# A change to a kernel

A Trainium2 kernel in Tile. Each change is traced through the code before it is run; then its result is given, and at the end why.

## The inputs

From the reference program:

~~~python
D_MODEL = 2048
BATCH = 1
SEQ = 256
DEPTH = 1
DEC_BATCH = 1
DEC_SEQ = 32
PAST_LEN = 128
CHUNK = 64
Q_BLOCK = 128
N_MEM = 256
EPS = 1e-6
NEG_INF = -1e30
GLA_HEADS = 4
GLA_DK = 128
GLA_DV = 256
GLA_GATE_RANK = 16
GLA_GATE_NORM = 16.0
DIFF_HEADS = 4
DIFF_DH = 64
DIFF_DV = 128
MEM_HEADS = 4
MEM_DH = 128
REL_BUCKETS = 32
REL_MAX_DIST = 128
D_FF = 5504
GLA_QK = GLA_HEADS * GLA_DK
GLA_V = GLA_HEADS * GLA_DV
DIFF_QK = DIFF_HEADS * 2 * DIFF_DH
DIFF_V = DIFF_HEADS * DIFF_DV
MEM_W = MEM_HEADS * MEM_DH
MIX_WIDTH = GLA_V + DIFF_V + MEM_W
SPLITS = (GLA_QK, GLA_QK, GLA_V, GLA_V, GLA_GATE_RANK, DIFF_QK, DIFF_QK, DIFF_V, MEM_W)
IN_WIDTH = GLA_QK * 2 + GLA_V * 2 + GLA_GATE_RANK + DIFF_QK * 2 + DIFF_V + MEM_W
kernel_name = 'hybrid_gla_diffattn_memory_macaron_step'
_first_inputs = setup_inputs
_narrow_inputs = setup_inputs
~~~

The reference program's inputs, by name, type and shape:

~~~text
x_prompt: float32 [1, 256, 2048]
x_sample: float32 [1, 32, 2048]
mem_prompt: float32 [1, 256, 2048]
cache_diff_k: float32 [1, 1, 128, 4, 128]
cache_diff_v: float32 [1, 1, 128, 4, 128]
state_gla: float32 [1, 1, 4, 128, 256]
cache_mem_k: float32 [1, 1, 256, 4, 128]
cache_mem_v: float32 [1, 1, 256, 4, 128]
rel_bias_table: float32 [32, 4]
norm_ffn1: float32 [1, 2048]
w_ffn1_in: float32 [1, 2048, 11008]
w_ffn1_out: float32 [1, 5504, 2048]
norm_mix: float32 [1, 2048]
w_in: float32 [1, 2048, 5136]
w_gla_g2: float32 [1, 16, 512]
b_gla_g: float32 [1, 512]
gla_out_norm: float32 [1, 256]
diff_q_norm: float32 [1, 64]
diff_k_norm: float32 [1, 64]
diff_lambda: float32 [1, 4, 64]
diff_out_norm: float32 [1, 128]
mem_norm: float32 [1, 2048]
w_mem_kv: float32 [1, 2048, 1024]
mem_q_norm: float32 [1, 128]
mem_k_norm: float32 [1, 128]
w_o: float32 [1, 2048, 2048]
norm_ffn2: float32 [1, 2048]
w_ffn2_in: float32 [1, 2048, 11008]
w_ffn2_out: float32 [1, 5504, 2048]
norm_final: float32 [1, 2048]
~~~

## The kernel

This version passes the check below. Parts that the changes do not touch are left out, as marked.

~~~python
import math
from collections import deque
from contextlib import ExitStack
import concourse.bass as bass
import concourse.tile as tile
from concourse import mybir
from concourse.masks import make_identity
from concourse._compat import with_exitstack
F32 = mybir.dt.float32
F32R = mybir.dt.float32r
I32 = mybir.dt.int32
AF = mybir.ActivationFunctionType
ALU = mybir.AluOpType
AX = mybir.AxisListType
PSUM = bass.MemoryType.PSUM
DRAM = bass.MemoryType.DRAM
P = 128
NT = 288
D = 2048
KB = 16
NF = 43
EPS = 1e-6
NEG = -1e30
LAM0 = 0.8 - 0.6 * math.exp(-0.0)
TT = ((0, 128), (128, 128), (256, 32))
ACT_SET = "natural_log_exp_and_others"
C_GQ, C_GK, C_GV, C_GR, C_GLR, C_DQ, C_DK, C_DV, C_MQ = 0, 512, 1024, 2048, 3072, 3088, 3600, 4112, 4624
G_MEM, G_F1, G_MQ, G_MIX, G_F2, G_FIN, G_BG, G_GO, G_DO, G_DQ, G_N = 0, 16, 32, 33, 49, 65, 81, 85, 87, 88, 89
AHEAD = 3
# ... lines 30 to 38 left out
):
    nc = tc.nc
    pe, dve, act, sp = nc.tensor, nc.vector, nc.scalar, nc.sync
    def pool(name, bufs=1, **kw):
        return ctx.enter_context(tc.tile_pool(name=name, bufs=bufs, **kw))
    const = pool("const")
    wsp = pool("wsp", 3)
    wrp = pool("wrp", 4)
    c4p = pool("c4p", 6)
    sqp = pool("sqp", 2)
# ... lines 49 to 51 left out
    ps2 = pool("ps2", 1, space=PSUM)
    dram = pool("dram", 1, space=DRAM)
    def c4(name):
        return c4p.tile([P, 1024], F32, tag="c4", name=name)
    def s1(name):
        return ps1.tile([P, 512], F32, tag="s1", name=name)
    def s2(name):
        return ps2.tile([P, 2, 512], F32, tag="s2", name=name)
    def sm(name):
        return smp.tile([P, 32], F32, tag="sm", name=name)
    def sq2(name):
        return sqp.tile([P, 2, NT], F32, tag="sq", name=name)
    def mm(out, lhsT, rhs, start=True, stop=True):
        pe.matmul(out, lhsT, rhs, start=start, stop=stop)
    def tr(out, in_):
        k = in_.shape[0]
        pe.transpose(out, in_, ident[:k, :k])
    def tt(out, a, b, op):
        dve.tensor_tensor(out, a, b, op=op)
    def mul(out, a, b):
        dve.tensor_tensor(out, a, b, op=ALU.mult)
    def ts(out, a, s):
        dve.tensor_scalar(out, a, s, None, op0=ALU.mult)
    def stt(out, a, s, b, op0, op1):
        dve.scalar_tensor_tensor(out, a, s, b, op0=op0, op1=op1)
    def split(hi, lo, src):
        act.copy(hi, src)
        tt(lo, src, hi.bitcast(F32), ALU.subtract)
    def gscale(out, src, g):
        act.activation(out, src, AF.Copy, scale=g)
    def gsplit(hi, lo, src, g):
        gscale(hi, src, g)
        stt(lo, src, g, hi.bitcast(F32), ALU.mult, ALU.subtract)
    def exp_tables():
        act.preload_act_table_set(ACT_SET)
    chunks = []
    def add_group(w, r0, nks, cols, nc_):
        for nk in nks:
            chunks.append((w, r0, nk, cols, nc_))
            r0 += nk * P
    HALVES = ((0, 22), (22, 43))
    def kparts(n):
        return [4] * (n // 4) + ([n % 4] if n % 4 else [])
    def add_ffn(wi, wo):
        F = NF * P
# ... lines 97 to 108 left out
    MIX = [(k, c, g) for k, c, n in (("dq", C_DQ, 2), ("dk", C_DK, 2), ("mq", C_MQ, 2), ("dv", C_DV, 2),
# ... lines 110 to 125 left out
    def load_chunk(i):
        w, r0, nk, cols, nc_ = chunks[i]
        t = wsp.tile([P, 1024], F32, tag="ws", name=f"ws{i}")
        n = nc_ * len(cols)
        v = t[:, :nk * n].rearrange("p (k c) -> p k c", c=n)
        for j, c0 in enumerate(cols):
            sp.dma_start(v[:, :, j * nc_:(j + 1) * nc_],
                         w[r0:r0 + nk * P, c0:c0 + nc_].rearrange("(k p) c -> p k c", p=P))
        staged[i] = t
    def split_chunk(i):
        w, r0, nk, cols, nc_ = chunks[i]
        n = nc_ * len(cols)
        t = staged.pop(i)
        wh = wrp.tile([P, 1024], F32R, tag="wh", name=f"wh{i}")
        wl = wrp.tile([P, 1024], F32R, tag="wl", name=f"wl{i}")
        split(wh[:, :n * nk], wl[:, :n * nk], t[:, :n * nk])
        halved[i] = tuple(a[:, :nk * n].rearrange("p (k c) -> p k c", c=n) for a in (wh, wl))
    def loads_to(i):
        while nxt[0] <= min(i, len(chunks) - 1):
            load_chunk(nxt[0])
            nxt[0] += 1
    def splits_to(i):
        while nxt[1] <= min(i, len(chunks) - 1):
            split_chunk(nxt[1])
            nxt[1] += 1
    def consume():
        i = nxt[2]
        nxt[2] += 1
        a = AHEAD if i >= 6 else 2
        splits_to(i + a)
        loads_to(i + a + 3)
        return chunks[i][2], halved.pop(i)
    class Thread:
        def __init__(self, lag):
            self.q, self.lag, self.ready = deque(), lag, 0
        def add(self, fn, mark=None, lag=None, delay=1, after=None):
            if not self.q:
                self.ready = max(self.ready, nxt[2] + delay)
            self.q.append((fn, mark, self.lag if lag is None else lag, after))
        def can(self):
            return self.q and self.ready <= nxt[2] and (self.q[0][3] is None or self.q[0][3] in done)
        def step(self):
            fn, mark, lag, after = self.q.popleft()
            if after:
                need(after)
            fn()
            self.ready = nxt[2] + lag
            if mark:
                done.add(mark)
        def pipe(self, steps, n, mark=None, lags=None):
            rounds = n + max(age for st in steps for _, age in st)
            for r in range(rounds):
                for k, st in enumerate(steps):
                    todo = [(fn, r - age) for fn, age in st if 0 <= r - age < n]
                    if todo:
                        self.add(lambda todo=todo: [fn(i) for fn, i in todo], lag=lags[k] if lags else None)
            if mark:
                self.add(lambda: None, mark)
    done = set()
    t_main, t_mem, t_diff, t_gla = threads = [Thread(1), Thread(2), Thread(2), Thread(2)]
    def side(most=2):
        for t in threads:
            if most and t.can():
                t.step()
                most -= 1
    def need(mark):
        while mark not in done:
            t = next(t for t in threads if any(x[1] == mark for x in t.q))
            t.step()
    def gemm(nchunk, xs, nblk=2):
        ps = psm.tile([P, 2, 512], F32, tag="m", name=f"m{nxt[2]}")
        k = 0
        for ci in range(nchunk):
            nk, (wh, wl) = consume()
            for part in range(2):
                for b in range(nblk):
                    cs = slice(b * P, (b + 1) * P)
                    o = ps[:, b, :NT]
                    for j in range(nk):
                        xh, xl = xs(k + j)
                        if part == 0:
                            mm(o, wh[:, j, cs], xh, ci == 0 and j == 0, False)
                            mm(o, wh[:, j, cs], xl, False, False)
                        else:
                            mm(o, wl[:, j, cs], xh, False, ci == nchunk - 1 and j == nk - 1)
            k += nk
            if ci < nchunk - 1:
                side()
        return ps
    fstack = [None]
    def open_ffn():
        st = ExitStack()
        fstack[0] = (st, st.enter_context(tc.tile_pool(name=f"h{nxt[2]}", bufs=1)),
                     st.enter_context(tc.tile_pool(name=f"ft{nxt[2]}", bufs=1)))
    def close_ffn():
        fstack[0][0].close()
    open_ffn()
    ft = fstack[0][2]
    gmem = ft.tile([16, P], F32, name="gmem")
    sp.dma_start(gmem, mem_norm.rearrange("o (r c) -> (o r) c", c=P))
    mems = {}
    def load_mem(j, parts=1):
        t = mems[j] = c4(f"mem{j}").rearrange("p (m c) -> p m c", c=512)
        src = mem_prompt[0, :, j * 512:(j + 1) * 512].rearrange("(m p) c -> p m c", p=P)
        n = 512 // parts
        for k in range(parts):
            cs = slice(k * n, (k + 1) * n)
            sp.dma_start(t[:, :, cs], src[:, :, cs])
            if parts > 1:
                loads_to(k)
    load_mem(0, 2)
    load_mem(1)
    loads_to(2)
    xtiles = {}
    def load_x(half, t):
        t0, n = TT[t]
        a = c4(f"x{half}{t}")
        src = x_prompt[0, t0:t0 + n] if t < 2 else x_sample[0]
        sp.dma_start(a[:n, :], src[:, half * 1024:(half + 1) * 1024])
        xtiles[half, t] = a
    garow = ft.tile([17, P], F32, name="garow")
    exp_tables()
    ident = const.tile([P, P], F32, name="ident")
    make_identity(nc, ident)
    ones = const.tile([P, P], F32, name="ones")
    dve.memset(ones, 1.0)
    x_res = const.tile([P, KB, NT], F32, name="x_res")
    uh = const.tile([P, KB, NT], F32R, name="uh")
    ul = const.tile([P, KB, NT], F32R, name="ul")
    acc = const.tile([P, 2, NT], F32, name="acc")
    G = const.tile([P, G_N], F32, name="G")
    dkc = const.tile([P, 4, P], F32, name="dkc")
    dvc = const.tile([P, 512], F32, name="dvc")
    Bx = const.tile([P, 4, 384], F32, name="Bx")
    Bs = const.tile([P, 160], F32, name="Bs")
    lam = const.tile([P, 1], F32, name="lam")
    mkn = ft.tile([P, P], F32, name="mkn")
    gdk = const.tile([P, 64], F32, name="gdk")
    mats = const.tile([P, 544], F32, name="mats")
    bones, tri, smask = mats[:, 0:128], mats[:, 128:256], mats[:, 256:544]
    bcols = bones.rearrange("p (b c) -> p b c", c=64)[:, :, 0]
    def gcol(i):
        return G[:, i:i + 1]
    def rsq(out, src, n, rows=P, scale=1.0):
        w = src.shape[1]
        v, r, t = (sm(f"rs{k}")[:rows, :w] for k in range(3))
        dve.tensor_scalar(v, src, 1.0 / n, EPS, op0=ALU.mult, op1=ALU.add)
        act.activation(r, v, AF.Ln)
        act.activation(r, r, AF.Exp, scale=-0.5)
        mul(t, v, r)
        stt(t, t, -0.5 * scale, r, ALU.mult, ALU.mult)
        stt(out, t, 1.5 * scale, r, ALU.add, ALU.mult)
    T3 = (0, 128, 160)
    def tok_sums(ps, blocks):
        for t, t0 in enumerate(T3):
            for j, b in enumerate(blocks):
                mm(ps[:, t:t + 1], b[:, t0:t0 + P], ones[:, 0:1], j == 0, j == len(blocks) - 1)
    def diags(r, d):
        d = d.rearrange("p (t c) -> p t c", c=P)
        for t in range(3):
            ts(d[:, t, :], ident, r[:, t:t + 1])
        return d
    def tok_spread(ps, diag):
        for t, t0 in enumerate(T3):
            mm(ps[:, t0:t0 + P], ones, diag[:, t, :])
    fresh = [True]
    def prep_sq(i):
        if fresh[0]:
            act.activation(acc, x_res[:, 2 * i:2 * i + 2, :], AF.Square)
            fresh[0] = False
        else:
            sq = sq2("sq")
            act.activation(sq, x_res[:, 2 * i:2 * i + 2, :], AF.Square)
            tt(acc, acc, sq, ALU.add)
    def prep_u(i, g0):
        for b in (2 * i, 2 * i + 1):
            gsplit(uh[:, b, :], ul[:, b, :], x_res[:, b, :], gcol(g0 + b))
    Rt = {}
    def later_R(name, tables=True):
        st = {}
        def a():
            if tables:
                exp_tables()
            ps = s1(f"ss_{name}")
            tok_sums(ps, [acc[:, 0, :], acc[:, 1, :]])
            st["r"] = sm(f"r_{name}")
            rsq(st["r"][:, 0:3], ps[:, 0:3], float(D))
            fresh[0] = True
            st["dg"] = diags(st["r"], sq2("dg").rearrange("p a c -> p (a c)")[:, :384])
        def b():
            ps = s1(f"sp_{name}")
            tok_spread(ps, st["dg"])
            R = const.tile([P, NT], F32, tag="R", name=f"R_{name}")
            act.copy(R, ps[:, :NT])
            Rt[0] = R
        t_main.add(a, lag=2)
        t_main.add(b, f"R_{name}")
    def Rb(n):
        return Rt[0].unsqueeze(1).to_broadcast([P, n, NT])
    hp = fstack[0][1]
    mTh = hp.tile([P, 22, NT], F32R, tag="hh", name="mTh").rearrange("p a t -> p (a t)")[:, :4096]
    mTl = hp.tile([P, 22, NT], F32R, tag="hl", name="mTl").rearrange("p a t -> p (a t)")[:, :4096]
    mTh = mTh.rearrange("p (k m) -> p k m", m=256)
    mTl = mTl.rearrange("p (k m) -> p k m", m=256)
    mss = sm("mss")
    mrs = sm("mrs")
    pt = s1("gT")
    tr(pt[:, :16], gmem)
    act.copy(G[:, :16], pt[:, :16])
    def mem_piece(i):
        j, q = divmod(i, 2)
        pv = s1(f"mt{i}").rearrange("p (k m) -> p k m", m=256)
        for k in range(2):
            for m in range(2):
                tr(pv[:, k, m * P:(m + 1) * P], mems[j][:, m, (2 * q + k) * P:(2 * q + k + 1) * P])
        for k in range(2):
            kb = 2 * i + k
            gsplit(mTh[:, kb, :], mTl[:, kb, :], pv[:, k, :], gcol(G_MEM + kb))
    def mem_squares(j):
        for m in range(2):
            act.activation(mems[j][:, m, :], mems[j][:, m, :], AF.Square, accum_out=mss[:, 4 * m + j:4 * m + j + 1])
    def gains_a():
        pt = s1("gT")
        tr(pt[:, :17], garow)
        act.copy(G[:, 16:33], pt[:, :17])
    def x_step(i):
        half, o = divmod(i, 4)
        ps = s2(f"xt{i}")
        for b in range(2):
            for t, (t0, n) in enumerate(TT):
                c = (2 * o + b) * P
                tr(ps[:, b, t0:t0 + n], xtiles[half, t][:n, c:c + P])
        act.copy(x_res[:, 2 * i:2 * i + 2, :], ps[:, :, :NT])
        prep_u(i, G_F1)
        prep_sq(i)
    mkT_p, mv_p = {}, {}
    def mem_group(g):
        ps = psm.tile([P, 2, 512], F32, tag="m", name=f"mm{g}")
        if g == 0:
            mem_piece(0)
            splits_to(0)
            loads_to(3)
            load_mem(2)
            mem_piece(1)
            splits_to(1)
            loads_to(4)
        for ci in range(8):
            nk, (wh, wl) = consume()
            for part in range(2):
                for m in range(2):
                    ms = slice(m * P, (m + 1) * P)
                    for j in range(nk):
                        k = 2 * ci + j
                        if part == 0:
                            mm(ps[:, m, :], mTh[:, k, ms], wh[:, j, :], k == 0, False)
                            mm(ps[:, m, :], mTl[:, k, ms], wh[:, j, :], False, False)
                        else:
                            mm(ps[:, m, :], mTh[:, k, ms], wl[:, j, :], False, k == 15)
            if g == 0:
                if ci < 6:
                    mem_piece(ci + 2)
                if ci % 2 == 0:
                    mem_squares(ci // 2)
                if ci == 0:
                    load_mem(3)
                for c, h, t in ((1, 0, 0), (2, 0, 1), (2, 0, 2), (3, 1, 0), (5, 1, 1), (6, 1, 2)):
                    if c == ci:
                        load_x(h, t)
                if ci == 3:
                    sp.dma_start(garow[0:16, :], norm_ffn1.rearrange("o (r c) -> (o r) c", c=P))
                    sp.dma_start(garow[16:17, :], mem_q_norm)
                if ci == 6:
                    t_main.add(gains_a)
                    for i in range(8):
                        t_main.add(lambda i=i: x_step(i), f"x{i}")
            if ci < 7:
                side()
        return ps
    def view(name):
        return c4(name).rearrange("p (m c) -> p m c", c=512)
    psk = mem_group(0)
    km = ft.tile([P, 2, 512], F32, tag="km", name="km")
    ks = sm("ks")
    km8 = km.rearrange("p m (h d) -> p (m h) d", d=P)
    def km_0():
        sp.dma_start(mkn, mem_k_norm.partition_broadcast(P))
        dve.reduce_sum(mrs[:, 0:2], mss[:, 0:8].rearrange("p (m j) -> p m j", j=4), axis=AX.X)
        rsq(mrs[:, 2:4], mrs[:, 0:2], float(D))
        for m in range(2):
            ts(km[:, m, :], psk[:, m, :], mrs[:, 2 + m:3 + m])
    def km_a():
        s = ft.tile([P, 2, 512], F32, tag="kq", name="kq")
        act.activation(s, km, AF.Square)
        dve.reduce_sum(ks[:, 0:8], s.rearrange("p m (h d) -> p (m h) d", d=P), axis=AX.X)
        rsq(ks[:, 8:16], ks[:, 0:8], 128.0)
    def km_b():
        for j in range(8):
            stt(km8[:, j, :], km8[:, j, :], ks[:, 8 + j:9 + j], mkn, ALU.mult, ALU.mult)
        sp.dma_start(mem_k_prompt[0, 0].rearrange("(m p) h d -> p m (h d)", p=P), km)
    def km_c():
        mkT_p[0] = c4("mkT_p").rearrange("p (h m) -> p h m", m=256)
        for g in range(2):
            pv = s1(f"mkt{g}").rearrange("p (h m) -> p h m", m=256)
            for h in range(2):
                for m in range(2):
                    tr(pv[:, h, m * P:(m + 1) * P], km8[:, 4 * m + 2 * g + h, :])
            gscale(mkT_p[0][:, 2 * g:2 * g + 2, :], pv, gcol(G_MQ))
    side()
    t_mem.add(km_0, delay=4)
    t_mem.add(km_a)
    psv = mem_group(1)
    mv_p = view("mv_p")
    def mv_0():
        for m in range(2):
            ts(mv_p[:, m, :], psv[:, m, :], mrs[:, 2 + m:3 + m])
    def mv_1():
        sp.dma_start(mem_v_prompt[0, 0].rearrange("(m p) h d -> p m (h d)", p=P), mv_p)
    need("x7")
    mv_0()
    for f in (km_b, km_c, mv_1):
        t_mem.add(f, delay=6)
    later_R("ffn1", tables=False)
    side()
    S = {}
    def lam_a():
        ld = S["ld"] = sq2("ld").rearrange("p a c -> p (a c)")[:, :256]
        sp.dma_start(ld, diff_lambda[0].rearrange("a d -> (a d)").unsqueeze(0).partition_broadcast(P))
        sp.dma_start(gdk, diff_k_norm.partition_broadcast(P))
        sp.dma_start(mats, c_mats[:, 128:672])
    def lam_b():
        l4 = S.pop("ld").rearrange("p (a b d) -> p a b d", a=2, b=2)
        pr = sq2("pr").rearrange("p a c -> p (a c)")[:, :128].rearrange("p (a d) -> p a d", d=64)
        mul(pr, l4[:, :, 0, :], l4[:, :, 1, :])
        lt = S["lt"] = sm("lt")
        dve.reduce_sum(lt[:, 0:2], pr, axis=AX.X)
        act.activation(lt[:, 2:4], lt[:, 0:2], AF.Exp)
        stt(lam, lt[:, 2:3], LAM0, lt[:, 3:4], ALU.add, ALU.subtract)
    def gains_b():
        a = S["grow"] = c4("grow")[:, :P]
        for r, n, src in ((G_MIX, 16, norm_mix), (G_F2, 16, norm_ffn2), (G_FIN, 16, norm_final), (G_BG, 4, b_gla_g),
                          (G_GO, 2, gla_out_norm), (G_DO, 1, diff_out_norm)):
            sp.dma_start(a[r - 33:r - 33 + n, :], src.rearrange("o (r c) -> (o r) c", c=P))
        for c in range(2):
            sp.dma_start(a[G_DQ - 33:G_DQ - 32, c * 64:(c + 1) * 64], diff_q_norm)
    def gains_c():
        pt = s1("gT")
        n = G_N - 33
        tr(pt[:, :n], S.pop("grow")[:n, :])
        act.copy(G[:, 33:], pt[:, :n])
        ts(gcol(G_DO), gcol(G_DO), 1.0 - LAM0)
    def mks_a():
        S["mks"] = view("mks")
        sp.dma_start(S["mks"], cache_mem_k[0, 0].rearrange("(m p) h d -> p m (h d)", p=P))
        S["mv_s"] = view("mv_s")
        sp.dma_start(S["mv_s"], cache_mem_v[0, 0].rearrange("(m p) h d -> p m (h d)", p=P))
    def mks_b(g):
        if g == 0:
            S["mkT_s"] = c4("mkT_s").rearrange("p (h m) -> p h m", m=256)
        pv = s1(f"mks{g}").rearrange("p (h m) -> p h m", m=256)
        for h in range(2):
            for m in range(2):
                tr(pv[:, h, m * P:(m + 1) * P], S["mks"][:, m, (2 * g + h) * P:(2 * g + h + 1) * P])
        gscale(S["mkT_s"][:, 2 * g:2 * g + 2, :], pv, gcol(G_MQ))
    def dks_a():
        S["dks"] = c4("dks")
        sp.dma_start(S["dks"][:, :512], cache_diff_k[0, 0].rearrange("p h d -> p (h d)"))
        sp.dma_start(dvc, cache_diff_v[0, 0].rearrange("p h d -> p (h d)"))
    def dks_b():
        pt_ = s1("dkst")
        for h in range(4):
            tr(pt_[:, h * P:(h + 1) * P], S["dks"][:, h * P:(h + 1) * P])
        gscale(dkc.rearrange("p h k -> p (h k)"), pt_, gcol(G_DQ))
    bias_d = dram.tile([4, 384], F32, name="bias_d")
    def bias_a():
        a = S["oh"] = c4("oh")
        sp.dma_start(a[:32, :384], c_onehot)
        sp.dma_start(a[:32, 384:388], rel_bias_table)
        sp.dma_start(a[:, 800:928], c_mats[:, 0:128])
    def bias_b():
        a = S["oh"]
        ps = s1("brow")
        mm(ps[:4, :384], a[:32, 384:388], a[:32, :384])
        act.copy(a[:4, 400:784], ps[:4, :384])
    def bias_c():
        sp.dma_start(bias_d, S["oh"][:4, 400:784])
    def bias_d_():
        a = S["hank"] = c4("hank").rearrange("p (h c) -> p h c", c=256)
        sp.dma_start(a, bass.AP(bias_d.tensor, bias_d.offset, [[1, P], [384, 4], [1, 256]]))
    def bias_e(g):
        pv = s1(f"bt{g}").rearrange("p (h c) -> p h c", c=256)
        for h in range(2):
            mm(pv[:, h, :], S["oh"][:, 800:928], S["hank"][:, 2 * g + h, :])
        act.copy(Bx[:, 2 * g:2 * g + 2, 128:384], pv)
    def bias_f():
        for h in range(4):
            sp.dma_start(Bs[32 * h:32 * h + 32, :], Bx[0:32, h, 128:288])
    def bias_g():
        dve.memset(Bx[0:64, :, 320:384], NEG)
        dve.tensor_copy(Bx[:, :, 0:128], Bx[:, :, 256:384])
    def wg2_a():
        S["wg2"] = c4("wg2")[:16, :512]
        sp.dma_start(S["wg2"], w_gla_g2[0])
    def s0_a():
        a = S["s0"] = c4("s0_s").rearrange("p (h e) -> p h e", e=256)
        sp.dma_start(a, state_gla[0, 0].rearrange("h d e -> d h e"))
    for f in (lam_a, lam_b, gains_b, gains_c, mks_a, lambda: mks_b(0), lambda: mks_b(1), dks_a, dks_b, bias_a, bias_b, bias_c, bias_d_,
              lambda: bias_e(0), lambda: bias_e(1), bias_f, bias_g):
        t_mem.add(f, lag=4)
    t_mem.add(wg2_a)
    t_mem.add(s0_a, "prep")
    def ffn(tag, mark, g_next, final=False):
        hp, fp = fstack[0][1], fstack[0][2]
        def ft(nm, bufs):
            return fp.tile([P, 2, NT], F32, tag=nm, bufs=bufs, name=f"{nm}_{tag}")
        def u(k):
            return uh[:, k, :], ul[:, k, :]
        for half, (a, b) in enumerate(HALVES):
            hh = hp.tile([P, 22, NT], F32R, tag="hh", name=f"hh{tag}{half}")
            hl = hp.tile([P, 22, NT], F32R, tag="hl", name=f"hl{tag}{half}")
            f = a
            while f < b:
# ... lines 547 to 565 left out
                if f == NF:
                    exp_tables()
                side()
            for g in range(8):
                ps = gemm(len(kparts(b - a)), lambda k: (hh[:, k, :], hl[:, k, :]))
                xs = x_res[:, 2 * g:2 * g + 2, :]
                if final and half == 1 and g == 7:
# ... lines 573 to 590 left out
    t4p = mstack.enter_context(tc.tile_pool(name="t4p", bufs=8))
    mxp = mstack.enter_context(tc.tile_pool(name="mxp", bufs=1))
    tlp = mstack.enter_context(tc.tile_pool(name="tlp", bufs=2))
    ttp = mstack.enter_context(tc.tile_pool(name="ttp", bufs=3))
    def t4(name, dt=F32):
        return t4p.tile([P, 4, NT], dt, tag="t4", name=name)
    def tL(name):
        return tlp.tile([P, 768], F32, tag="tL", name=name)
    def tT(name):
        return ttp.tile([P, 512], F32, tag="tT", name=name)
    cdh = mxp.tile([P, 8, NT], F32R, name="cdh")
    cdl = mxp.tile([P, 8, NT], F32R, name="cdl")
    aTs = [mxp.tile([P, NT], F32, name=f"aT{i}") for i in range(2)]
    for a in aTs:
        dve.memset(a, 0.0)
    dec = mxp.tile([P, 4, 5], F32, name="dec")
    junk = mxp.tile([P, P], F32, name="junk")
    glr = mxp.tile([16, NT], F32, name="glr")
    rsm = mxp.tile([P, 9], F32, name="rsm")
    rsd = mxp.tile([P, 18], F32, name="rsd")
    osum = mxp.tile([P, 18], F32, name="osum")
    M = {}
    MS = 128 ** -0.5
    def head_sums(thread, key, rhs, n, w, out, scale):
        st = {}
        def a(g):
            if g == 0:
                st["sq"] = {}
            sq = st["sq"][g] = sq2("hsq")
            act.activation(sq, M[key][:, 2 * g:2 * g + 2, :], AF.Square)
        def b():
            ps = s1(f"hs_{key}")
            for g in range(2):
                for j in range(2):
                    h = 2 * g + j
                    for t in range(2):
                        c = (t * 4 + h) * w
                        mm(ps[:, c:c + w], st["sq"][g][:, j, t * P:(t + 1) * P], rhs)
                    mm(ps[32 * h:32 * h + 32, 8 * w:9 * w], st["sq"][g][:, j, 256:288], rhs)
            rsq(out, ps[:, 0:9 * w], n, scale=scale)
        thread.add(lambda: (a(0), a(1)))
        thread.add(b)
    def mem_a(i):
        st = M["mem", i] = {}
        q = M["mq"]
        ps = s2("msc")
        if i < 4:
            for b in range(2):
                mm(ps[:, b, :256], q[:, i, b * P:(b + 1) * P], mkT_p[0][:, i, :])
            st["s"], st["rs"] = ps[:, :, :256], rsm[:, 0:8].rearrange("p (t h) -> p t h", h=4)[:, :, i]
        else:
            for h in range(4):
                mm(ps[32 * h:32 * h + 32, 0, :256], q[:, h, 256:288], S["mkT_s"][:, h, :])
            st["s"], st["rs"] = ps[:, 0:1, :256], rsm[:, 8:9]
    def mem_e(i):
        st = M["mem", i]
        sv, rs = st["s"], st["rs"]
        n = sv.shape[1]
        p = st["p"] = tT("mp")[:, :256 * n].rearrange("p (a m) -> p a m", m=256)
        m = st["m"] = sm("mx")
        dve.reduce_max(m[:, 0:n], sv, axis=AX.X)
        stt(m[:, 2:2 + n], m[:, 0:n], -1.0, rs, ALU.mult, ALU.mult)
        for q in range(n):
            act.activation(p[:, q, :], sv[:, q, :], AF.Exp, bias=m[:, 2 + q:3 + q], scale=rs[:, q:q + 1],
                           accum_out=m[:, 4 + q:5 + q])
    def mem_n(i):
        st = M["mem", i]
        m, p = st["m"], st["p"]
        n = p.shape[1]
        dve.reciprocal(m[:, 6:6 + n], m[:, 4:4 + n])
        for q in range(n):
            ts(p[:, q, :], p[:, q, :], m[:, 6 + q:7 + q])
    def mem_b(i):
        st = M["mem", i]
        n = 2 if i < 4 else 1
        pt_ = s1("mpT")[:, :256 * n]
        pv = pt_.rearrange("p (b q) -> p b q", b=2)
        for mb in range(2):
            for b in range(n):
                tr(pv[:, mb, b * P:(b + 1) * P], st["p"][:, b, mb * P:(mb + 1) * P])
        pT = tT("mpTs")[:, :256 * n]
        act.copy(pT, pt_)
        st["pT"] = pT.rearrange("p (b q) -> p b q", b=2)
    def mem_c(i):
        pT = M.pop(("mem", i))["pT"]
        ps = s1("mo")
# ... lines 677 to 686 left out
    DS = 64 ** -0.5
    def dk_a(t):
        t0, n = TT[t]
        st = M["dkt", t] = {}
        ps = st["ps"] = s1("dkt")
        for h in range(4):
            tr(ps[:n, h * P:(h + 1) * P], M["dk"][:, h, t0:t0 + n])
        sq = tT("dkq")
# ... lines 695 to 702 left out
    def dk_b(t):
        t0, n = TT[t]
        o = M.pop(("dkt", t))["o"]
        dst = diff_k_prompt[0, 0, t0:t0 + n] if t < 2 else diff_k_sample[0, 0]
        sp.dma_start(dst.rearrange("p h d -> p (h d)"), o[:n, :])
        pv = s1("dkb").rearrange("p (h k) -> p h k", k=P)
        for h in range(4):
            tr(pv[:, h, :n], o[:n, h * P:(h + 1) * P])
        gscale(M["dk"][:, :, t0:t0 + n], pv[:, :, :n], gcol(G_DQ))
    def dv_a(t):
        t0, n = TT[t]
        if t == 0:
            M["dvt"] = mxp.tile([P, 3, 512], F32, tag="tk", name="dvt")
        ps = s1("dvt")
        for h in range(4):
            tr(ps[:n, h * P:(h + 1) * P], M["dv"][:, h, t0:t0 + n])
        act.copy(M["dvt"][:n, t, :], ps[:n, :])
    def dv_out():
        sp.dma_start(diff_v_prompt[0, 0].rearrange("(t p) h d -> p t (h d)", p=P), M["dvt"][:, 0:2, :])
        sp.dma_start(diff_v_sample[0, 0].rearrange("p h d -> p (h d)"), M["dvt"][:32, 2, :])
    SEG_P, SEG_S = ((0, 128), (128, 384)), ((0, 160),)
    def diff_a(i):
        st = M["diff", i] = {}
        q, k = M["dq"], M["dk"]
        ps = st["s"] = s2("dsc")
# ... lines 728 to 737 left out
    def diff_s(i):
        st = M["diff", i]
        ps = st["s"]
        L = st["L"] = tL("dL")[:, :768 if i < 4 else 320].rearrange("p (c k) -> p c k", c=2)
# ... lines 742 to 752 left out
    def diff_e(i):
        st = M["diff", i]
        L, m, segs = st["L"], st["m"], SEG_P if i < 4 else SEG_S
        ns = len(segs)
        for j, (c0, c1) in enumerate(segs):
            for c in range(2):
                k = c * ns + j
                act.activation(L[:, c, c0:c1], L[:, c, c0:c1], AF.Exp, bias=m[:, 4 + k:5 + k],
                               accum_out=m[:, 8 + k:9 + k])
    def diff_n(i):
        st = M["diff", i]
        L, m, segs = st["L"], st["m"], SEG_P if i < 4 else SEG_S
        ns = len(segs)
        dve.reciprocal(m[:, 12:12 + 2 * ns], m[:, 8:8 + 2 * ns])
        ts(m[:, 12 + ns:12 + 2 * ns], m[:, 12 + ns:12 + 2 * ns], lam[:, 0:1])
        for j, (c0, c1) in enumerate(segs):
            ts(L[:, 1, c0:c1], L[:, 1, c0:c1], m[:, 12 + ns + j:13 + ns + j])
            stt(L[:, 0, c0:c1], L[:, 0, c0:c1], m[:, 12 + j:13 + j], L[:, 1, c0:c1], ALU.mult, ALU.subtract)
    def diff_b(i):
        st = M["diff", i]
# ... lines 773 to 788 left out
        ps = s1("do").rearrange("p (t d) -> p t d", d=P)
# ... lines 790 to 808 left out
    def od_a():
        od = M["od"]
        rsq(osum[:, 9:18], osum[:, 0:9], 128.0)
        mul(od, od, osum[:, 9:18].unsqueeze(2).to_broadcast([P, 9, P]))
    def od_b(g):
        od = M["od"]
        ps = s1("odt")
# ... lines 816 to 825 left out
    def gla_z(hp_):
        if hp_ == 0:
            M["GB"] = t4("GB")
        ps = s2("gz")
        for j in range(2):
            h = 2 * hp_ + j
            mm(ps[:, j, :NT], S["wg2"][:, h * P:(h + 1) * P], glr)
        for j in range(2):
            h = 2 * hp_ + j
            dve.tensor_scalar(M["GB"][:, h, :], ps[:, j, :NT], gcol(G_BG + h), None, op0=ALU.add)
    def gla_g1():
        s, gb = t4("S"), M["GB"]
        M["S"] = s
        act.activation(s, gb, AF.Abs)
        act.activation(s, s, AF.Exp, scale=-1.0)
    def gla_g2():
        s, gb = M["S"], M["GB"]
        act.activation(s, s, AF.Ln, bias=1.0)
        stt(gb, gb, 0.0, s, ALU.min, ALU.subtract)
    def gla_g3():
        s, gb = M["S"], M["GB"]
        for h in range(4):
            dve.tensor_tensor_scan(s[:, h, :], smask, gb[:, h, :], 0.0, op0=ALU.mult, op1=ALU.add)
        act.activation(gb, s, AF.Exp, scale=1.0 / 16.0)
    def gla_g4():
        gb = M["GB"]
        dve.tensor_copy(dec[:, :, 0:4], gb[:, :, 0:256].rearrange("p h (c t) -> p h c t", t=64)[:, :, :, 63])
        dve.tensor_copy(dec[:, :, 4:5], gb[:, :, 287:288])
    def gla_k1(g):
        s = M["S"][:, 2 * g:2 * g + 2, :]
        e = M["E3", g] = sq2("E3")
        for h in range(2):
            b = s[:, h, 0:256].rearrange("p (c t) -> p c t", t=64)
            tt(e[:, h, 0:256].rearrange("p (c t) -> p c t", t=64),
               b[:, :, 63:64].to_broadcast([P, 4, 64]), b, ALU.subtract)
        tt(e[:, :, 256:288], s[:, :, 287:288].to_broadcast([P, 2, 32]), s[:, :, 256:288], ALU.subtract)
        act.activation(e, e, AF.Exp, scale=1.0 / 16.0)
        act.activation(s, s, AF.Exp, scale=-1.0 / 16.0)
    def gla_k2(g):
        s, k = M["S"][:, 2 * g:2 * g + 2, :], M["gk"][:, 2 * g:2 * g + 2, :]
        mul(s, s, k)
        mul(k, k, M.pop(("E3", g)))
    def gla_kdt(t):
        t0, n = TT[t]
        if t == 0:
            M["kdt"] = mxp.tile([P, 3, 512], F32, tag="tk", name="kdt")
        ps = s1("kdt")
        for h in range(4):
            tr(ps[:n, h * P:(h + 1) * P], M["gk"][:, h, t0:t0 + n])
        act.copy(M["kdt"][:n, t, :], ps[:n, :])
    def gla_v(h):
        raw = M.pop(("gv", h))
        hs = slice(h * 256, (h + 1) * 256)
        ps = s1("gvt")
        for t in range(2):
            for b in range(2):
                tr(ps[:, t * 256 + b * P:t * 256 + (b + 1) * P], raw[:, b, t * P:(t + 1) * P])
        for t in range(2):
            act.copy(M["gvt"][t][:, hs], ps[:, t * 256:(t + 1) * 256])
        ps = s1("gvts")
        for b in range(2):
            tr(ps[:32, b * P:(b + 1) * P], raw[:, b, 256:288])
        act.copy(M["gvt"][2][:32, hs], ps[:32, :256])
    def gla_A(h):
        ke, qe = M["S"], M["GB"]
        ps = s1("gA")
        for t, (t0, n) in enumerate(TT):
            mm(ps[:n, t0:t0 + n], ke[:, h, t0:t0 + n], qe[:, h, t0:t0 + n])
        aT = aTs[h % 2]
        for t in range(2):
# ... lines 896 to 903 left out
        st = M["st", h] = c4("st").rearrange("p (c e) -> p c e", e=256)
        act.copy(st[:, 0, :], pe_[:, 0:256])
        act.copy(st[:, 2, :], pe_[:, 256:512])
    def gla_B(h):
        st = M["st", h]
# ... lines 909 to 914 left out
        mm(pS[:, :256], kdt[0:32, 2, h * P:(h + 1) * P], gvt[2][0:32, h * 256:(h + 1) * 256])
        stt(st[:, 1, :], st[:, 0, :], dec[:, h, 1:2], po[:, 0:256], ALU.mult, ALU.add)
        stt(st[:, 2, :], st[:, 1, :], dec[:, h, 2:3], st[:, 2, :], ALU.mult, ALU.add)
        stt(st[:, 3, :], st[:, 2, :], dec[:, h, 3:4], po[:, 256:512], ALU.mult, ALU.add)
        ss = M["ss", h] = tT("gss")
        stt(ss[:, :256], S["s0"][:, h, :], dec[:, h, 4:5], pS[:, :256], ALU.mult, ALU.add)
    def gla_C(h):
        st = M.pop(("st", h))
        aT, qe, gvt, s0 = aTs[h % 2], M["GB"], M["gvt"], S["s0"]
        sp.dma_start(gla_state_prompt[0, 0, h], st[:, 3, :])
        sp.dma_start(gla_state_sample[0, 0, h], M.pop(("ss", h))[:, :256])
        ps = s2("go")
        for b in range(2):
            vs = slice(h * 256 + b * P, h * 256 + (b + 1) * P)
            es = slice(b * P, (b + 1) * P)
            mm(ps[:, b, 0:128], gvt[0][:, vs], aT[:, 0:128], True, False)
            mm(ps[:, b, 64:128], st[:, 0, es], qe[:, h, 64:128], False, True)
            mm(ps[:, b, 128:256], gvt[1][:, vs], aT[:, 128:256], True, False)
            mm(ps[:, b, 128:192], st[:, 1, es], qe[:, h, 128:192], False, False)
            mm(ps[:, b, 192:256], st[:, 2, es], qe[:, h, 192:256], False, True)
            mm(ps[:, b, 256:288], gvt[2][0:32, vs], aT[0:32, 256:288], True, False)
            mm(ps[:, b, 256:288], s0[:, h, es], qe[:, h, 256:288], False, True)
        if h % 2 == 0:
            M["O", h // 2] = t4("O")
        O = M["O", h // 2][:, 2 * (h % 2):2 * (h % 2) + 2, :]
        dve.tensor_copy(O, ps[:, :, :NT])
        sq = M["gsq", h] = sq2("gsq")
        act.activation(sq, O, AF.Square)
    def silu_r():
        for r in M["sgr"]:
            act.activation(r, r, AF.Silu)
        exp_tables()
    def gla_D(h):
        sq = M.pop(("gsq", h))
        ps = s1("gn")
        tok_sums(ps, [sq[:, 0, :], sq[:, 1, :]])
        O = M["O", h // 2][:, 2 * (h % 2):2 * (h % 2) + 2, :]
        mul(O, O, M["sgr"][h // 2][:, 2 * (h % 2):2 * (h % 2) + 2, :])
        r = sm("gr")
        rsq(r[:, 0:3], ps[:, 0:3], 256.0)
        M["gdg", h] = diags(r, tT("gdg")[:, :384])
    def gla_E(h):
        ps = s1("gsp")
        tok_spread(ps, M.pop(("gdg", h)))
        if h % 2 == 0:
            M["cat", h // 2] = (t4("gch", F32R), t4("gcl", F32R))
        for b in range(2):
            j = 2 * (h % 2) + b
            o = M["O", h // 2][:, j, :]
            stt(o, o, gcol(G_GO + b), ps[:, :NT], ALU.mult, ALU.mult)
        js = slice(2 * (h % 2), 2 * (h % 2) + 2)
        ch, cl = M["cat", h // 2]
        split(ch[:, js, :], cl[:, js, :], M["O", h // 2][:, js, :])
    later_R("mix", tables=False)
    def u(k):
        return uh[:, k, :], ul[:, k, :]
    for kind, c0, g in MIX:
        if kind == "glr":
            ps = psm.tile([P, 2, 512], F32, tag="m", name="mglr")
            nk, (wh, wl) = consume()
            for j in range(nk):
                o = ps[:16, 0, :NT]
                mm(o, wh[:, j, :], uh[:, j, :], j == 0, False)
                mm(o, wh[:, j, :], ul[:, j, :], False, False)
                mm(o, wl[:, j, :], uh[:, j, :], False, j == nk - 1)
            mul(glr, ps[:16, 0, :NT], Rt[0][:16, :])
            for f in (lambda: gla_z(0), lambda: gla_z(1), gla_g1, gla_g2):
                t_gla.add(f)
            t_gla.add(gla_g3, "E1")
            t_gla.add(gla_g4)
            side()
            continue
        ps = gemm(4, u)
        need("R_mix")
        pv = ps[:, :, :NT]
        if kind in ("mq", "dq", "dk", "dv", "gk"):
            if g == 0:
                M[kind] = t4(kind)
            mul(M[kind][:, 2 * g:2 * g + 2, :], pv, Rb(2))
        if kind == "gr":
            if g % 2 == 0:
                M.setdefault("sgr", []).append(t4("sgr"))
            raw = M["sgr"][g // 2][:, 2 * (g % 2):2 * (g % 2) + 2, :]
            mul(raw, pv, Rb(2))
        elif kind == "gk" and g == 1:
            for j in range(2):
                t_gla.add(lambda j=j: gla_k1(j))
                t_gla.add(lambda j=j: gla_k2(j), lag=1)
        elif kind == "mq" and g == 1:
            head_sums(t_mem, "mq", ones[:, 0:1], 128.0, 1, rsm, MS)
            t_mem.pipe([[(mem_a, 0), (mem_c, 2), (mem_b, 1), (mem_e, 0)], [(mem_n, 0)]], 5, "mem", lags=(1, 2))
        elif kind == "dq" and g == 1:
            head_sums(t_diff, "dq", bcols, 64.0, 2, rsd, DS)
        elif kind == "dk" and g == 1:
            t_diff.pipe([[(dk_b, 1), (dk_a, 0)]], 3)
        elif kind == "dv" and g == 1:
            for t in range(3):
                t_diff.add(lambda t=t: dv_a(t), lag=1)
            t_diff.pipe([[(diff_a, 0), (diff_c, 2), (diff_b, 1), (diff_s, 0)], [(diff_e, 0)], [(diff_n, 0)]], 5,
                        lags=(1, 1, 2))
            t_diff.add(dv_out, lag=1)
            t_diff.add(od_a)
            for k in range(3):
                t_diff.add(lambda k=k: od_b(k), "diff" if k == 2 else None, lag=1)
        elif kind == "gq":
            need("E1")
            raw = sq2("gqraw")
            mul(raw, pv, Rb(2))
            qe = M["GB"][:, 2 * g:2 * g + 2, :]
            stt(qe, raw, 128 ** -0.5, qe, ALU.mult, ALU.mult)
        elif kind == "gv":
            if g == 0:
                need("mem")
                M["gvt"] = [c4(f"gvt{t}") for t in range(3)]
            raw = M["gv", g] = sq2("gvraw")
            mul(raw, pv, Rb(2))
            t_gla.add(lambda g=g: gla_v(g), lag=1)
            if g == 0:
                for t in range(3):
                    t_gla.add(lambda t=t: gla_kdt(t), lag=1, after="diff")
                t_gla.add(silu_r, lag=0)
            def f1(g=g):
                gla_A(g)
                if g:
                    gla_D(g - 1)
            def f2(g=g):
                if g:
                    gla_E(g - 1)
                gla_B(g)
            t_gla.add(f1, lag=1)
            t_gla.add(f2, lag=1)
            t_gla.add(lambda g=g: gla_C(g), lag=1)
            if g == 3:
                t_gla.add(lambda: gla_D(3), delay=2)
                t_gla.add(lambda: gla_E(3), "gla")
        side()
    for half in range(2):
        if half == 1:
            need("gla")
        for g in range(8):
            if half == 0:
                ps = gemm(2, lambda k: (cdh[:, k, :], cdl[:, k, :]))
            else:
                ps = gemm(2, lambda k: tuple(a[:, k % 4, :] for a in M["cat", k // 4]))
            xs = x_res[:, 2 * g:2 * g + 2, :]
            tt(xs, xs, ps[:, :, :NT], ALU.add)
            if half == 1:
                prep_sq(g)
                prep_u(g, G_F2)
            side()
    mstack.close()
    later_R("ffn2", tables=False)
    open_ffn()
    Y = {}
    last_sq = []
    def final_pair(g):
        if not Y:
            for t in range(3):
                for hf in range(2):
                    Y[t, hf] = c4(f"y{t}{hf}")
        xp = x_res[:, 2 * g:2 * g + 2, :]
        xg = fstack[0][2].tile([P, 2, NT], F32, tag="sg", bufs=2, name="xg")
        for b in range(2):
            ts(xg[:, b, :], xp[:, b, :], gcol(G_FIN + 2 * g + b))
        if g < 7:
            prep_sq(g)
        hf, c0 = divmod(g * 256, 1024)
        def f():
            ps = s1("yt")
            for t in range(2):
                for b in range(2):
                    tr(ps[:, t * 256 + b * P:t * 256 + (b + 1) * P], xg[:, b, t * P:(t + 1) * P])
            for t in range(2):
                act.copy(Y[t, hf][:, c0:c0 + 256], ps[:, t * 256:(t + 1) * 256])
            ps = s1("yts")
            for b in range(2):
                tr(ps[:, b * P:(b + 1) * P], xg[:, b, 160:288])
            act.copy(Y[2, hf][96:128, c0:c0 + 256], ps[96:128, :256])
        t_main.add(f, f"y{g}", delay=2)
        if g == 6:
            def f7():
                ps = s1("yss0")
                tok_sums(ps, [acc[:, 0, :], acc[:, 1, :]])
                act.copy(yr[:, 4:7], ps[:, 0:3])
            t_main.add(f7)
    yr = sm("yr")
    ffn("b", "R_ffn2", None, final=True)
    ps = s1("yss")
    for j in range(2):
        for t, t0 in enumerate(T3):
            mm(ps[:, 4 * j + t:4 * j + t + 1], last_sq[0][:, j, t0:t0 + P], ones[:, 0:1])
    tt(yr[:, 8:11], ps[:, 0:3], yr[:, 4:7], ALU.add)
    tt(yr[:, 8:11], ps[:, 4:7], yr[:, 8:11], ALU.add)
    rsq(yr[:, 0:3], yr[:, 8:11], float(D))
    need("y7")
    for k, (hf, t, parts) in enumerate(((0, 0, 2), (0, 1, 1), (0, 2, 1), (1, 2, 1), (1, 0, 1), (1, 1, 1))):
        rows = slice(0, P) if t < 2 else slice(96, P)
        dst = y_prompt[0, t * P:(t + 1) * P] if t < 2 else y_sample[0]
        n = 1024 // parts
        for c in range(0, 1024, n):
            y = Y[t, hf][rows, c:c + n]
            if k % 2 == 0:
                ts(y, y, yr[rows, t:t + 1])
            else:
                gscale(y, y, yr[rows, t:t + 1])
            sp.dma_start(dst[:, hf * 1024 + c:hf * 1024 + c + n], y)
    close_ffn()
_INS = ['x_prompt', 'x_sample', 'mem_prompt', 'cache_diff_k', 'cache_diff_v', 'state_gla', 'cache_mem_k',
# ... lines 1123 to 1125 left out
_OUTS = [(1, 256, 2048), (1, 32, 2048), (1, 1, 256, 4, 128), (1, 1, 256, 4, 128), (1, 1, 4, 128, 256),
         (1, 1, 256, 4, 128), (1, 1, 256, 4, 128), (1, 1, 32, 4, 128), (1, 1, 32, 4, 128), (1, 1, 4, 128, 256)]
def _bucket(rel):
    n = abs(rel)
    b = n
    if n >= 8:
        b = 8 + sum(n >= e for e in (12, 16, 23, 32, 46, 64, 91))
    return b + (16 if rel > 0 else 0)
def _consts():
    import numpy as _np
# ... lines 1136 to 1145 left out
    for i in range(383):
        oh[_bucket(i - 255), i] = 1.0
    return m, oh
def kernel(**inputs):
    import numpy as _np
# ... lines 1151 to 1153 left out
    from concourse.bass_utils import run_bass_kernel_spmd as _run
    nc = _bacc.Bacc("TRN2", target_bir_lowering=False, num_devices=1, dynamic_dma_scratch_size=1024)
    arrays, args = {}, []
    given = [(name, _np.ascontiguousarray(inputs[name])) for name in _INS]
    for name, a in given + list(zip(("c_mats", "c_onehot"), _consts())):
        arrays[f"in_{name}_dram"] = a
        args.append(nc.dram_tensor(f"in_{name}_dram", a.shape, _mybir.dt.from_np(a.dtype), kind="ExternalInput").ap())
    for i, shape in enumerate(_OUTS):
        args.append(nc.dram_tensor(f"out_{i}_dram", shape, _mybir.dt.float32, kind="ExternalOutput").ap())
# ... lines 1163 to 1165 left out
    r = _run(nc, [arrays], core_ids=[0])
    return tuple(r.results[0][f"out_{i}_dram"] for i in range(len(_OUTS)))
~~~

## The check

Each version is built for the chip and then run in the instruction-level simulator with its race detector on. The run must end, and the outputs must be finite and agree with the reference within bounds. A version can fail by a data race, a semaphore race, a deadlock, NaN or inf, wrong values, a read of memory that it has not written, or a refusal by the build. The simulator fills memory that was never written with NaN and refuses most reads of bytes that still belong to an earlier tile. Tile gives a tile its slot at its first write; tiles of one tag take their slots in the order in which the code first writes them, while other ready work may be reordered; a deadlock over slots is found when the kernel is built.

## Change 1, to the kernel above

~~~diff
--- before.py
+++ after.py
@@ -252,7 +252,7 @@
     x_res = const.tile([P, KB, NT], F32, name="x_res")
     uh = const.tile([P, KB, NT], F32R, name="uh")
     ul = const.tile([P, KB, NT], F32R, name="ul")
-    acc = const.tile([P, 2, NT], F32, name="acc")
+    acc = const.tile([P, NT], F32, name="acc")
     G = const.tile([P, G_N], F32, name="G")
     dkc = const.tile([P, 4, P], F32, name="dkc")
     dvc = const.tile([P, 512], F32, name="dvc")
@@ -266,60 +266,45 @@
     bcols = bones.rearrange("p (b c) -> p b c", c=64)[:, :, 0]
     def gcol(i):
         return G[:, i:i + 1]
-    def rsq(out, src, n, rows=P, scale=1.0):
+    def rsq(out, src, n, rows=P, scale=1.0, tiles=None):
         w = src.shape[1]
-        v, r, t = (sm(f"rs{k}")[:rows, :w] for k in range(3))
+        v, r, t = tiles or (sm(f"rs{k}")[:rows, :w] for k in range(3))
         dve.tensor_scalar(v, src, 1.0 / n, EPS, op0=ALU.mult, op1=ALU.add)
         act.activation(r, v, AF.Ln)
         act.activation(r, r, AF.Exp, scale=-0.5)
         mul(t, v, r)
         stt(t, t, -0.5 * scale, r, ALU.mult, ALU.mult)
         stt(out, t, 1.5 * scale, r, ALU.add, ALU.mult)
+    def rsq_all(out, sums, n):
+        ps = s1("sums")
+        mm(ps[:, :NT], ones, sums)
+        w = sq2("rw")
+        rsq(out, ps[:, :NT], n, tiles=(w[:, 0, :], w[:, 1, :], sums))
     T3 = (0, 128, 160)
-    def tok_sums(ps, blocks):
+    def tok_sums(ps, block):
         for t, t0 in enumerate(T3):
-            for j, b in enumerate(blocks):
-                mm(ps[:, t:t + 1], b[:, t0:t0 + P], ones[:, 0:1], j == 0, j == len(blocks) - 1)
-    def diags(r, d):
-        d = d.rearrange("p (t c) -> p t c", c=P)
-        for t in range(3):
-            ts(d[:, t, :], ident, r[:, t:t + 1])
-        return d
-    def tok_spread(ps, diag):
-        for t, t0 in enumerate(T3):
-            mm(ps[:, t0:t0 + P], ones, diag[:, t, :])
+            mm(ps[:, t:t + 1], block[:, t0:t0 + P], ones[:, 0:1])
     fresh = [True]
     def prep_sq(i):
+        sq = sq2("sq")
+        act.activation(sq, x_res[:, 2 * i:2 * i + 2, :], AF.Square)
         if fresh[0]:
-            act.activation(acc, x_res[:, 2 * i:2 * i + 2, :], AF.Square)
+            tt(acc, sq[:, 0, :], sq[:, 1, :], ALU.add)
             fresh[0] = False
         else:
-            sq = sq2("sq")
-            act.activation(sq, x_res[:, 2 * i:2 * i + 2, :], AF.Square)
-            tt(acc, acc, sq, ALU.add)
+            for j in range(2):
+                tt(acc, acc, sq[:, j, :], ALU.add)
     def prep_u(i, g0):
         for b in (2 * i, 2 * i + 1):
             gsplit(uh[:, b, :], ul[:, b, :], x_res[:, b, :], gcol(g0 + b))
     Rt = {}
-    def later_R(name, tables=True):
-        st = {}
-        def a():
-            if tables:
-                exp_tables()
-            ps = s1(f"ss_{name}")
-            tok_sums(ps, [acc[:, 0, :], acc[:, 1, :]])
-            st["r"] = sm(f"r_{name}")
-            rsq(st["r"][:, 0:3], ps[:, 0:3], float(D))
+    def later_R(name):
+        def f():
+            R = const.tile([P, NT], F32, tag="R", name=f"R_{name}")
+            rsq_all(R, acc, float(D))
             fresh[0] = True
-            st["dg"] = diags(st["r"], sq2("dg").rearrange("p a c -> p (a c)")[:, :384])
-        def b():
-            ps = s1(f"sp_{name}")
-            tok_spread(ps, st["dg"])
-            R = const.tile([P, NT], F32, tag="R", name=f"R_{name}")
-            act.copy(R, ps[:, :NT])
             Rt[0] = R
-        t_main.add(a, lag=2)
-        t_main.add(b, f"R_{name}")
+        t_main.add(f, f"R_{name}")
     def Rb(n):
         return Rt[0].unsqueeze(1).to_broadcast([P, n, NT])
     hp = fstack[0][1]
@@ -334,13 +319,12 @@
     act.copy(G[:, :16], pt[:, :16])
     def mem_piece(i):
         j, q = divmod(i, 2)
-        pv = s1(f"mt{i}").rearrange("p (k m) -> p k m", m=256)
-        for k in range(2):
-            for m in range(2):
-                tr(pv[:, k, m * P:(m + 1) * P], mems[j][:, m, (2 * q + k) * P:(2 * q + k + 1) * P])
         for k in range(2):
             kb = 2 * i + k
-            gsplit(mTh[:, kb, :], mTl[:, kb, :], pv[:, k, :], gcol(G_MEM + kb))
+            ps = s1(f"mt{kb}")[:, :256]
+            for m in range(2):
+                tr(ps[:, m * P:(m + 1) * P], mems[j][:, m, (2 * q + k) * P:(2 * q + k + 1) * P])
+            gsplit(mTh[:, kb, :], mTl[:, kb, :], ps, gcol(G_MEM + kb))
     def mem_squares(j):
         for m in range(2):
             act.activation(mems[j][:, m, :], mems[j][:, m, :], AF.Square, accum_out=mss[:, 4 * m + j:4 * m + j + 1])
@@ -407,10 +391,11 @@
     km = ft.tile([P, 2, 512], F32, tag="km", name="km")
     ks = sm("ks")
     km8 = km.rearrange("p m (h d) -> p (m h) d", d=P)
-    def km_0():
+    def km_r():
         sp.dma_start(mkn, mem_k_norm.partition_broadcast(P))
         dve.reduce_sum(mrs[:, 0:2], mss[:, 0:8].rearrange("p (m j) -> p m j", j=4), axis=AX.X)
         rsq(mrs[:, 2:4], mrs[:, 0:2], float(D))
+    def km_0():
         for m in range(2):
             ts(km[:, m, :], psk[:, m, :], mrs[:, 2 + m:3 + m])
     def km_a():
@@ -431,8 +416,8 @@
                     tr(pv[:, h, m * P:(m + 1) * P], km8[:, 4 * m + 2 * g + h, :])
             gscale(mkT_p[0][:, 2 * g:2 * g + 2, :], pv, gcol(G_MQ))
     side()
-    t_mem.add(km_0, delay=4)
-    t_mem.add(km_a)
+    t_mem.add(km_r, lag=3)
+    t_mem.add(km_0)
     psv = mem_group(1)
     mv_p = view("mv_p")
     def mv_0():
@@ -442,9 +427,9 @@
         sp.dma_start(mem_v_prompt[0, 0].rearrange("(m p) h d -> p m (h d)", p=P), mv_p)
     need("x7")
     mv_0()
-    for f in (km_b, km_c, mv_1):
+    for f in (mv_1, km_a, km_b, km_c):
         t_mem.add(f, delay=6)
-    later_R("ffn1", tables=False)
+    later_R("ffn1")
     side()
     S = {}
     def lam_a():
@@ -946,26 +931,22 @@
         exp_tables()
     def gla_D(h):
         sq = M.pop(("gsq", h))
-        ps = s1("gn")
-        tok_sums(ps, [sq[:, 0, :], sq[:, 1, :]])
+        tt(sq[:, 0, :], sq[:, 0, :], sq[:, 1, :], ALU.add)
         O = M["O", h // 2][:, 2 * (h % 2):2 * (h % 2) + 2, :]
         mul(O, O, M["sgr"][h // 2][:, 2 * (h % 2):2 * (h % 2) + 2, :])
-        r = sm("gr")
-        rsq(r[:, 0:3], ps[:, 0:3], 256.0)
-        M["gdg", h] = diags(r, tT("gdg")[:, :384])
+        r = M["gr", h] = tT("gr")[:, :NT]
+        rsq_all(r, sq[:, 0, :], 256.0)
     def gla_E(h):
-        ps = s1("gsp")
-        tok_spread(ps, M.pop(("gdg", h)))
+        r = M.pop(("gr", h))
         if h % 2 == 0:
             M["cat", h // 2] = (t4("gch", F32R), t4("gcl", F32R))
         for b in range(2):
-            j = 2 * (h % 2) + b
-            o = M["O", h // 2][:, j, :]
-            stt(o, o, gcol(G_GO + b), ps[:, :NT], ALU.mult, ALU.mult)
+            o = M["O", h // 2][:, 2 * (h % 2) + b, :]
+            stt(o, o, gcol(G_GO + b), r, ALU.mult, ALU.mult)
         js = slice(2 * (h % 2), 2 * (h % 2) + 2)
         ch, cl = M["cat", h // 2]
         split(ch[:, js, :], cl[:, js, :], M["O", h // 2][:, js, :])
-    later_R("mix", tables=False)
+    later_R("mix")
     def u(k):
         return uh[:, k, :], ul[:, k, :]
     for kind, c0, g in MIX:
@@ -1063,7 +1044,7 @@
                 prep_u(g, G_F2)
             side()
     mstack.close()
-    later_R("ffn2", tables=False)
+    later_R("ffn2")
     open_ffn()
     Y = {}
     last_sq = []
@@ -1094,7 +1075,7 @@
         if g == 6:
             def f7():
                 ps = s1("yss0")
-                tok_sums(ps, [acc[:, 0, :], acc[:, 1, :]])
+                tok_sums(ps, acc)
                 act.copy(yr[:, 4:7], ps[:, 0:3])
             t_main.add(f7)
     yr = sm("yr")
~~~

### Trace

1. The hunks in order:
 - `acc` shrinks from [P,2,NT] to [P,NT].
 - `rsq` gains `tiles`. New `rsq_all` uses one `s1` bank and one `sq` slot ("rw").
 - `tok_sums` takes one block. `diags` and `tok_spread` go.
 - `prep_sq` always takes an `sq` tile and folds its two halves into `acc`.
 - `later_R` becomes one step writing `R` in tag "R".
 - `mem_piece` uses one `s1` tile per block.
 - `km_0` is split into `km_r` and `km_0`, and `km_a` moves after `mv_1`.
 - `gla_D` calls `rsq_all` with an output in tag `tT` ("gr"). `gla_E` reads it and no longer uses `s1`.
 - The `later_R` calls and `f7` follow the new signatures.

2. Values of `acc`. At i=0, `tt(acc, sq[:, 0, :], sq[:, 1, :])` sets it. For i=1..7 two adds follow, so all 16 blocks are summed for each `later_R`. `fresh[0] = True` is set in the later `f`, before the next first `prep_sq`. `f7` passes `acc`, and its block slices start at 0, 128 and 160 with width 128, so they end at 288. The sum before the change is reproduced.

3. `rsq_all`. `mm(ps[:, :NT], ones, sums)` is a 128x128 by 128x288 product. Its 1152 bytes fit one 2 KiB bank, and every row holds the column total. Is `tiles=(w0, w1, sums)` destructive too early? `t = sums` is first written by `mul(t, v, r)`, and `v` depends on the matmul that read `sums`; Tile also tracks the write-after-read. `tensor_scalar` has one PSUM input, and the other operands are in SBUF. The arithmetic holds.

4. `later_R`. Tag "R" has one slot, and the previous R's readers all come earlier in the code. `Rt[0]` is set under the mark that `need("R_mix")` waits for. Beside "rw", the only `sq` tile likely to be long-lived is `ld`, which `lam_b` frees. Two slots suffice here.

5. `km_r` and `km_0`. With n the chunk count after group 0, `km_r` is ready at n+1 and `km_0` at n+4. `side()` runs at n+1..n+7 inside `mem_group(1)`, and `t_mem` is second of the four threads with two steps allowed. So both run before `mv_0` reads `mrs`. `ks` is written in `km_a`, which now precedes `km_b` in one queue. Activation functions mixed with Silu only cost table loads. This closes.

6. `mem_piece`. `ps` is [P,256], and the two transposes fill columns 0:128 and 128:256. `gsplit` takes [P,256] on both sides. The shapes agree.

7. `gla_D` and the `sq` tag, which has `bufs` 2. During `rsq_all` the tile `gsq` stays open to the end, because it serves as `t`, and "rw" needs the other slot. Who else can hold it? `raw = M["gv", g] = sq2("gvraw")` is open until `gla_v(g)`.

8. Queue order in `t_gla`: v0, kdt×3, silu, f1(0), f2(0), C(0), v1, f1(1)=[A(1), D(0)], f2(1)=[E(0), B(1)], C(1), v2, and so on. The `MIX` tail is left out, so take the four gv gemms as adjacent, with nxt = n after gv0. `t_gla` makes at most one step per `side()`.
 - n+1..n+3: v0, kdt0, kdt1. n+4: gvraw1 is written, then kdt2.
 - n+5..n+7: silu, f1(0), f2(0). n+8: gvraw2 is written, then C(0) writes gsq0.
 - n+9: v1. n+10: f1(1), which contains D(0).
 Delays through `after="diff"` only increase the backlog.

9. Does gsq0 already deadlock before the change, with gvraw1 and gvraw2 open? No: v1's transposes need only `s1`, and nothing queued there waits for gsq0. gvraw1 is freed and gsq0 takes that slot.

10. Now D(0). The slots hold gvraw2 and gsq0. gsq0 is freed only after `rsq_all` finishes, which needs rw0. So rw0 waits for gvraw2, which needs v2's transposes into `s1("gvt")` and `s1("gvts")`. Meanwhile the `sums` bank is filled, and its only reader is the `tensor_scalar` that writes rw0, so that bank stays held.

11. How many `s1` banks exist? The Trainium skill gives eight 2 KiB banks per partition. `ps2` holds one two-bank tile. `psk` is read by `km_0` while `psv` accumulates, so `psm` needs at least two two-bank tiles. That leaves at most two for `s1`. With `sums` held, one remains.

12. What takes that bank before v2? B(1) comes first in the code. Its `po` is consumed by `stt` into `st`, which does not need rw0, so it can be freed. `pS` is read by `stt(ss[:, :256], ...)`, whose `ss = tT("gss")`. In tag `tT`, gr0 is written by D(0) in the code before gss1. First writes keep that order, and gr0 is the last output of `rsq_all`. So gss1 waits for gr0 and `pS` stays held.

13. If `pS` is an `s1` tile (its allocation is among the left-out lines of `gla_B`), both banks are held by `sums` and `pS`. The cycle is: rw0 waits for gvraw2, gvraw2 for v2's bank, that bank for `pS`, `pS` for gss1, gss1 for gr0, gr0 for rw0. If `pS` lies in `s2`, v2 could use the remaining bank and the cycle opens.

14. Was the cycle there before? The old `gla_D` read its `s1` sums into `sm` tiles and wrote `gdg` in `tT`. No `sq` slot was needed, so gr0's counterpart never waited for gvraw2. The new edge comes from `sq2("rw")`. The same shape recurs at D(1) with gvraw3 open.

15. Weighing. The arithmetic, shapes and moved mem steps close. The serious risk is the third claimant on a two-slot `sq` tag while an `s1` bank is held. It depends on the unseen `MIX` order and the tag of `pS`, but the backlog and the bank budget point toward it. The forecast is a slot deadlock found at build.

Verdict before the run: it deadlocks (chance of passing: 33 in 100).

### Result

The version deadlocked.

~~~text
DeadlockException: Deadlock detected!
Tile ws369_12115 (needed by I-12116, InstDMACopy from kernel.py::132) is waiting for a slot of tag 'ws' of pool 'wsp' (bufs=3); all of that tag's slots are held by ws366_11965, ws367_12019, ws368_12060.
Tile rw_12104 (needed by I-12105, InstTensorScalarPtr from kernel.py::272) is waiting for a slot of tag 'sq' of pool 'sqp' (bufs=2); all of that tag's slots are held by gsq_12012, gvraw_11991.
Tile go_12190 (needed by I-12191, InstMatmult from kernel.py::65) is waiting for a slot of tag 's2' of pool 'ps2' (bufs=1); all of that tag's slots are held by gKo_12147.
If the tiles on a line above must be live at the same time, raise bufs= for their tag or give some of them another tag.
  line 1144, in kernel: with _tile.TileContext(nc) as tc:
~~~

## Trying a fix

Step 10 found it: rw_12104 is D's scratch, refused because gsq_12012 and gvraw_11991 fill both sq slots. The go_12190 line puts the stalled bank in s2, held by gKo_12147, rather than step 13's s1. D must need no third sq tile.

~~~diff
--- before.py
+++ after.py
@@ -276,9 +276,8 @@
         stt(t, t, -0.5 * scale, r, ALU.mult, ALU.mult)
         stt(out, t, 1.5 * scale, r, ALU.add, ALU.mult)
-    def rsq_all(out, sums, n):
+    def rsq_all(out, sums, spare, n):
         ps = s1("sums")
         mm(ps[:, :NT], ones, sums)
-        w = sq2("rw")
-        rsq(out, ps[:, :NT], n, tiles=(w[:, 0, :], w[:, 1, :], sums))
+        rsq(out, ps[:, :NT], n, tiles=(out, spare, sums))
     T3 = (0, 128, 160)
     def tok_sums(ps, block):
@@ -302,5 +301,5 @@
         def f():
             R = const.tile([P, NT], F32, tag="R", name=f"R_{name}")
-            rsq_all(R, acc, float(D))
+            rsq_all(R, acc, sq2("rw")[:, 0, :], float(D))
             fresh[0] = True
             Rt[0] = R
@@ -936,5 +935,5 @@
         mul(O, O, M["sgr"][h // 2][:, 2 * (h % 2):2 * (h % 2) + 2, :])
         r = M["gr", h] = tT("gr")[:, :NT]
-        rsq_all(r, sq[:, 0, :], 256.0)
+        rsq_all(r, sq[:, 0, :], sq[:, 1, :], 256.0)
     def gla_E(h):
         r = M.pop(("gr", h))
~~~

After the add, the second half of gsq is dead and can hold r; out can hold v, which is last read before out is finally written. D then takes no new sq slot. The output's slot in tT or R is claimed earlier, and gsq still stays open through the whole of rsq_all. Earlier tT tiles end before D, so a second slot cycle is possible but unlikely. Chance of passing: 80 in 100.

The patched version passed the check.

The run confirms that `gla_D` passes once it takes no `sq` tile of its own; the patched version was not run on a chip. It cures the fault, but `gr` and `R` are now claimed by the first write of `rsq` instead of the last, and the pass does not tell the effect of that apart from the effect of the `sq` slot saved. "puts the stalled bank in s2" goes further than the message: that line shows `go` waiting for the `s2` slot that `gKo` holds, and not whether `pS` lies in it. "Earlier tT tiles end before D" leans on left-out lines.

## Why change 1 failed

The deciding rule is in the message: a tile waits until its tag has a free slot. A helper's scratch therefore counts against its caller's open tiles of that tag, and the release of the other slot must not depend on work that itself waits for the call. Before the change the scratch of `rsq` came from tag `sm`, and the last reader of `gsq` was a matmul, so `gla_D` claimed no second `sq` slot.

On a chip. The build stops while the instructions are being ordered, so no program exists and nothing reaches a chip.

The trace in hindsight. The forecast was right. Steps 7 and 10 decided it: `gsq` open as scratch, a `gvraw` in the other slot, `rw` a third claimant.

Step 11 states its count as a bound; the pool lines of `psm` and `ps1` are left out, so the exact number of `s1` banks is not shown.

Steps 12 and 13 rest on left-out lines of `gla_B`: the tag of `pS` and the ring through `gss` remain unproved, and the message lists no `tT` or `s1` wait. It does list an `s2` wait that the trace did not foresee: `gKo`, whose allocation is left out, still holds the one `s2` slot. If `po` lies in that tile, "so it can be freed" in step 12 does not stand. If `pS` lies in it, the last sentence of step 13 falls too, because the version deadlocked all the same. The pass of the patched version does not show which resource shut the ring on that side.

Step 8 assumed the left-out `MIX` tail, and the message does not show which head the `gvraw` belongs to.

To carry over. When a helper gains a tile from a small shared tag, check each caller for tiles of that tag it keeps open across the call, and whether the remaining slot's holder is released only by work that waits for the call.
